# A change to a kernel

A Trainium2 kernel in Tile for eight cores. Each change is traced through the code before it is run; then its result is given, and at the end why.

## The inputs

From the reference program:

~~~python
D_MODEL = 1024
BATCH = 1
SEQ = 1024
DEPTH = 1
MLSTM_HEADS = 4
MLSTM_HEAD_DIM = 256
MLSTM_WIDTH = MLSTM_HEADS * MLSTM_HEAD_DIM
CONV_WIDTH = 4
CHUNK = 64
POOL_WINDOWS = (2, 4, 8, 16)
POOL_GROUPS = len(POOL_WINDOWS)
POOL_GROUP_DIM = 128
POOL_WIDTH = POOL_GROUPS * POOL_GROUP_DIM
N_BRANCHES = 2
D_FF = int(math.ceil((8 * D_MODEL / 3) / 256) * 256)
EPS = 1e-6
SPLIT_SIZES = (2 * MLSTM_WIDTH, MLSTM_WIDTH, MLSTM_WIDTH, MLSTM_HEADS, MLSTM_HEADS, POOL_WIDTH, N_BRANCHES * D_MODEL)
N_IN = sum(SPLIT_SIZES)
kernel_name = "hybrid_mlstm_pool_gated_block"
_drawn_inputs = setup_float32
def setup_float32(seed: int = 0) -> dict:
    key = jax.random.key(0)
    ks = jax.random.split(key, 20)
    nrm = lambda k, shape, scale: jax.random.normal(k, shape, jnp.float32) * scale
    return {
        "x": nrm(ks[0], (BATCH, SEQ, D_MODEL), 1.0),
        "norm1_g": 1.0 + nrm(ks[1], (DEPTH, D_MODEL), 0.02),
        "w_in": nrm(ks[2], (DEPTH, D_MODEL, N_IN), D_MODEL ** -0.5),
        "conv_qk": nrm(ks[3], (DEPTH, CONV_WIDTH, 2 * MLSTM_WIDTH), CONV_WIDTH ** -0.5),
        "b_igate": nrm(ks[4], (DEPTH, MLSTM_HEADS), 0.1),
        "b_fgate": jnp.tile(jnp.linspace(3.0, 6.0, MLSTM_HEADS, dtype=jnp.float32)[None], (DEPTH, 1))
                   + nrm(ks[5], (DEPTH, MLSTM_HEADS), 0.1),
        "mh_norm_g": 1.0 + nrm(ks[6], (DEPTH, MLSTM_WIDTH), 0.02),
        "w_pool": nrm(ks[7], (DEPTH, POOL_GROUPS, POOL_GROUP_DIM, POOL_GROUP_DIM), POOL_GROUP_DIM ** -0.5),
        "pool_scale": 1.0 + nrm(ks[8], (DEPTH, POOL_WIDTH), 0.1),
        "w_branch_a": nrm(ks[9], (DEPTH, MLSTM_WIDTH, D_MODEL), MLSTM_WIDTH ** -0.5),
        "w_branch_b": nrm(ks[10], (DEPTH, POOL_WIDTH, D_MODEL), POOL_WIDTH ** -0.5),
        "b_gate": nrm(ks[11], (DEPTH, N_BRANCHES * D_MODEL), 0.01),
        "w_out": nrm(ks[12], (DEPTH, D_MODEL, D_MODEL), D_MODEL ** -0.5),
        "norm2_g": 1.0 + nrm(ks[13], (DEPTH, D_MODEL), 0.02),
        "w_ffn_gate": nrm(ks[14], (DEPTH, D_MODEL, D_FF), D_MODEL ** -0.5),
        "w_ffn_up": nrm(ks[15], (DEPTH, D_MODEL, D_FF), D_MODEL ** -0.5),
        "w_ffn_down": nrm(ks[16], (DEPTH, D_FF, D_MODEL), D_FF ** -0.5),
        "final_norm_g": 1.0 + nrm(ks[17], (D_MODEL,), 0.02),
    }
def setup_float32(seed=0):
    import zlib
    import numpy as np
    out = dict(_drawn_inputs(seed))
    spreads = {}
    factors = {'norm1_g': 3.864,
     'b_igate': 64.0,
     'mh_norm_g': 8.0,
     'b_gate': 21.437,
     'norm2_g': 4.108,
     'final_norm_g': 8.251}
    for name, (base, spread) in spreads.items():
        noise = np.random.default_rng([zlib.crc32(name.encode()), seed]).standard_normal(out[name].shape)
        drawn = base * np.exp(spread * noise) if base else spread * noise
        out[name] = __import__('jax').numpy.asarray(drawn.astype(out[name].dtype))
    for name, factor in factors.items():
        out[name] = (out[name] * factor).astype(out[name].dtype)
    return out
def setup_inputs():
    return {k: jnp.asarray(v).astype(jnp.bfloat16) for k, v in setup_float32(0).items()}
~~~

## The kernel

This version passes the check below. Parts that the changes do not touch are left out, as marked.

~~~python
import numpy as np
from concourse import bass, mybir
from concourse.libnrt import (
    TRN2_NUM_CORES_PER_NODE,
    PhysicalAddress,
    get_dma_mask_from_physical,
    logical_to_physical_core_id,
)
from concourse.kernels.custom_comms.operand import DstId, remote_transfer
NODE = TRN2_NUM_CORES_PER_NODE
BF = mybir.dt.bfloat16
F32 = mybir.dt.float32
I32 = mybir.dt.int32
ALU = mybir.AluOpType
ACT = mybir.ActivationFunctionType
ET = mybir.EngineType
EPS = 1e-6
NEG = -1.0e30
LN64 = float(np.log(64.0))
LIMIT = 3
FC = [(0, 512), (512, 512), (1024, 384)]
def input_shard_spec():
    return {
        "b_igate": (None, ("core_a", "core_b")),
        "b_fgate": (None, ("core_a", "core_b")),
        "mh_norm_g": (None, ("core_a", "core_b")),
        "w_ffn_gate": (None, None, "hbm"),
        "w_ffn_up": (None, None, "hbm"),
        "w_ffn_down": (None, "hbm", None),
    }
def phys_by_rank(arm):
    base = arm.logical - arm.logical % 8
    return [
        logical_to_physical_core_id(base + r, arm.node_id_4, trn_type="TRN2")
        for r in range(8)
    ]
def split_mask(mask, share):
    eng = [e for e in range(16) if mask >> e & 1]
    out, at = [], 0
    for i in range(len(share)):
        k = round(len(eng) * sum(share[: i + 1]) / sum(share)) - at
        out.append(sum(1 << e for e in eng[at : at + k]))
        at += k
    return out
def pair_send(tc, cc, sem, moves, share=None):
    for arm in tc.SwitchCoreId([ET.Pool]):
        rank = arm.logical % 8
        to = phys_by_rank(arm)[rank ^ 1]
        pa = PhysicalAddress.from_phys(to)
        masks = split_mask(get_dma_mask_from_physical(arm.pa.phys, to), share or [1] * len(moves))
        cc.remote_dma_fused(
            [
                remote_transfer(
                    dst_ids=[DstId(rid=pa.rid, pnc=pa.pnc)],
                    dma_engine_mask=m,
                    remote_sem=sem.sem,
                    src=s,
                    dst=d,
                )
                for m, (s, d) in zip(masks, moves)
            ]
        )
    return 16
def gather_send(tc, cc, sem, src, dst_of):
    total = set()
    for arm in tc.SwitchCoreId([ET.Pool]):
        chip = phys_by_rank(arm)
        pa = PhysicalAddress.from_phys(chip[0])
        total.add(sum(get_dma_mask_from_physical(c, chip[0]).bit_count() for c in chip))
        cc.remote_dma_fused(
            [
                remote_transfer(
                    dst_ids=[DstId(rid=pa.rid, pnc=pa.pnc)],
                    dma_engine_mask=get_dma_mask_from_physical(arm.pa.phys, chip[0]),
                    remote_sem=sem.sem,
                    src=src,
                    dst=dst_of(arm.logical % 8),
                )
            ]
        )
    (inc,) = total
    return inc
def rsqrt16(eng, tmp, out, x):
    n = x.shape[-1]
    y, w, y1 = tmp[:, 0:n], tmp[:, n : 2 * n], tmp[:, 2 * n : 3 * n]
    eng.tensor_scalar(y.bitcast(I32), x.bitcast(I32), -0.5, 1597463007.0, ALU.mult, ALU.add)
    for seed, c, dst in ((y, -3.0, y1), (y1, -12.0, out)):
        if n == 1:
            eng.scalar_tensor_tensor(w, seed, x, seed, ALU.mult, ALU.mult)
        else:
            eng.tensor_tensor(w, seed, x, ALU.mult)
            eng.tensor_tensor(w, w, seed, ALU.mult)
        eng.scalar_tensor_tensor(dst, w, c, seed, ALU.add, ALU.mult)
def kernel(tc, ins, outs):
    nc = tc.nc
    out = outs[0]
    V, S, G, T, SP = nc.vector, nc.scalar, nc.gpsimd, nc.tensor, nc.sync
    x_d = ins["x"][0]
    w_in = ins["w_in"][0]
    with (
# ... lines 101 to 103 left out
        tc.psum_pool(name="pm", bufs=5) as pm,
        tc.psum_pool(name="pt", bufs=2) as pt,
        tc.psum_pool(name="ps", bufs=1) as ps,
        tc.manual_schedule(),
    ):
        def w2(shape, dt, name):
            return bp.tile(shape, dt, name=name, tag="w2", bufs=5)
        def bank(shape=(128, 512), name="mm"):
            return pm.tile(list(shape), F32, name="mm")
        xt = ap.tile([128, 8, 1024], BF, name="xt", tag="xt")
        wq = wp.tile([128, 8, 128], BF, name="wq", tag="q1")
        wk = wp.tile([128, 8, 128], BF, name="wk", tag="q2")
        wv = wp.tile([128, 8, 136], BF, name="wv", tag="q3")
        wo = wp.tile([128, 8, 2, 128], BF, name="wo", tag="q4")
        wgt = [wp.tile([128, 8, 512], BF, name=f"wgt{c}", tag=f"g{c}") for c in range(4)]
        wpi = wp.tile([128, 8, 512], BF, name="wpi", tag="g4")
        wpl = wp.tile([128, 4, 128], BF, name="wpl")
        wb = wp.tile([128, 4, 1024], BF, name="wb", tag="g5")
        wa = [wp.tile([128, 4, 1024], BF, name=f"wa{i}", tag=f"wa{i}") for i in range(2)]
        wou = [wp.tile([128, 4, 1024], BF, name=f"wou{i}", tag=f"wou{i}") for i in range(2)]
        def kview(ap_):
            return ap_.rearrange("(k p) c -> p k c", p=128)
        queue = []
        def ld(o, i):
            d = SP.dma_start(out=o, in_=i)
            if len(queue) >= LIMIT:
                tc.add_manual_dep(d.ins, queue[-LIMIT].ins.name,
                                  mybir.DependencyInfo(mybir.DependencyClass.Sync, mybir.DependencyReason.DATA),
                                  reason="prefetch depth")
            queue.append(d)
        idb = ap.tile([128, 128], BF, name="idb")
        idf = ap.tile([128, 128], F32, name="idf")
        def eye(t):
            G.memset(t[:], 1.0)
            G.affine_select(out=t[:], in_=t[:], compare_op=ALU.is_equal, fill=0.0, base=0,
                            pattern=[[-1, 128]], channel_multiplier=1)
        eye(idb)
        n1r = ap.tile([8, 128], BF, name="n1r")
        S.dma_start(out=n1r[:], in_=ins["norm1_g"][0].rearrange("(k p) -> k p", p=128))
        svc = ap.tile([8, 128], BF, name="svc")
# ... lines 144 to 147 left out
        SP.dma_start(out=wq[:], in_=kview(w_in[:, bass.ds(pid_s * 128, 128)]))
        SP.dma_start(out=wk[:], in_=kview(w_in[:, bass.ds(pid_s * 128 + 1024, 128)]))
        for b in range(4, 8):
            SP.dma_start(out=xt[:, b, :], in_=x_d[b * 128 : (b + 1) * 128, :])
        SP.dma_start(out=wv[:, :, 0:128], in_=kview(w_in[:, bass.ds(pid_s * 128 + 2048, 128)]))
        SP.dma_start(out=wv[:, :, 128:136], in_=kview(w_in[:, 4096:4104]))
# ... lines 154 to 171 left out
        sv = ap.tile([64, 128], BF, name="sv")
        G.memset(sv[:], 0.0)
        def rows(a):
            return a.rearrange("(k p) -> k p", p=128)
        cq = ins["conv_qk"][0]
        G.dma_start(out=svc[0:4, :], in_=cq[:, bass.ds(pid_g * 128, 128)])
        G.dma_start(out=svc[4:8, :], in_=cq[:, bass.ds(pid_g * 128 + 1024, 128)])
        eye(idf)
        onef = ap.tile([128, 128], F32, name="onef")
        G.memset(onef[:], 1.0)
        hT = ap.tile([128, 8, 1040], BF, name="hT", tag="hT")
        G.memset(hT[:, :, 0:16], 0.0)
        zq = ap.tile([128, 1027], BF, name="zq", tag="z0")
        zk = ap.tile([128, 1027], BF, name="zk", tag="z1")
        G.memset(zq[:, 0:3], 0.0)
        G.memset(zk[:, 0:3], 0.0)
        rsB = ap.tile([128, 1040], F32, name="rsB", tag="t4b")
        G.memset(rsB[:, 0:16], 0.0)
        bif = ap.tile([128, 2], BF, name="bif")
        G.dma_start(out=bif[:, 0:1], in_=ins["b_igate"][0:1, :].to_broadcast([128, 1]))
        G.dma_start(out=bif[:, 1:2], in_=ins["b_fgate"][0:1, :].to_broadcast([128, 1]))
        G.dma_start(out=sv[0:8, :], in_=rows(ins["norm2_g"][0]))
        G.dma_start(out=sv[8:12, :], in_=rows(ins["pool_scale"][0]))
        G.dma_start(out=sv[12:28, :], in_=rows(ins["b_gate"][0]))
        mh = rows(ins["mh_norm_g"][0])
        G.dma_start(out=sv[36:37, :], in_=mh[bass.ds(half_g, 1), :])
        G.dma_start(out=sv[37:38, :], in_=mh[bass.ds(1 - half_g, 1), :])
# ... lines 199 to 202 left out
        rc = ap.tile([128, 4, 128], F32, name="rc", tag="rc")
# ... lines 204 to 209 left out
        caus = ap.tile([128, 128], F32, name="caus")
        G.memset(caus[:], 0.0)
        G.affine_select(out=caus[:], in_=caus[:], compare_op=ALU.is_ge, fill=NEG, base=0,
                        pattern=[[1, 128]], channel_multiplier=-1)
        mask0 = ap.tile([128, 128], F32, name="mask0")
        mask1 = ap.tile([128, 128], F32, name="mask1")
        G.memset(mask0[:, 64:128], 0.0)
        G.memset(mask1[:, 0:64], NEG)
        stri = ap.tile([8, 8], F32, name="stri")
        G.memset(stri[:], 1.0)
        G.affine_select(out=stri[:], in_=stri[:], compare_op=ALU.is_gt, fill=0.0, base=0,
                        pattern=[[1, 8]], channel_multiplier=-1)
        ohe = ap.tile([8, 2, 4], F32, name="ohe")
# ... lines 223 to 226 left out
        ex = ap.tile([1, 8], F32, name="ex")
        G.memset(ex[:], 0.0)
        vf = ap.tile([128, 8, 257], BF, name="vf")
        G.memset(vf[:, :, 256:257], 1.0)
        kT = ap.tile([128, 2, 1024], BF, name="kT")
        vin = ap.tile([128, 2, 8, 128], BF, name="vin")
        q2 = ap.tile([128, 2, 512], BF, name="q2")
        hmT = ap.tile([128, 4, 2, 2, 64], BF, name="hmT")
        h2T = vin
        rB = ap.tile([128, 2, 128], F32, name="rB")
        prt = ap.tile([128, 1024], BF, name="prt")
        vec = ap.tile([128, 40], F32, name="vec")
        n1f = ap.tile([128, 8], F32, name="n1f")
        diag = ap.tile([128, 8, 128], BF, name="diag", tag="diag")
        ssq = ap.tile([128, 8], F32, name="ssq")
        rstd = ap.tile([128, 8], F32, name="rstd")
        rt = ap.tile([128, 12], F32, name="rt")
        qs = ap.tile([128, 512], BF, name="qs")
        zif = ap.tile([128, 8, 8], F32, name="zif")
        xo = ap.tile([128, 1024], BF, name="xo")
        def square(b):
            junk = w2([128, 1024], BF, "junk")
            S.activation(junk[:], xt[:, b, :], ACT.Square, scale=0.5, accum_out=ssq[:, b : b + 1])
        tps = {}
        def xpose(b):
            tps[b] = pt.tile([128, 8, 128], BF, name="tp")
            for k in range(8):
                T.transpose(tps[b][:, k, :], xt[:, b, k * 128 : (k + 1) * 128], idb[:])
        def hevac(b, ks=8):
            V.tensor_tensor(
                hT[:, 0:ks, 16 + b * 128 : 16 + (b + 1) * 128], tps[b][:, 0:ks],
                n1f[:, 0:ks].unsqueeze(2).to_broadcast([128, ks, 128]), ALU.mult)
            for k in range(ks, 8):
                S.activation(hT[:, k, 16 + b * 128 : 16 + (b + 1) * 128], tps[b][:, k], ACT.Copy, scale=n1f[:, k : k + 1])
        def rs_chain(hf):
            sl = slice(4 * hf, 4 * hf + 4)
            V.tensor_scalar(ssq[:, sl], ssq[:, sl], 256 * EPS, None, ALU.add)
            rsqrt16(V, rt[:], rstd[:, sl], ssq[:, sl])
        rps = {}
        def rs_bcast(hf):
            p = bank()
            for b in range(4):
                c = 4 * hf + b
                T.matmul(p[:, b * 128 : (b + 1) * 128], rstd[:, c : c + 1].to_broadcast([128, 128]), idf[:],
                         start=True, stop=True)
            rps[hf] = p
        def rs_copy(hf):
            S.copy(rsB[:, 16 + hf * 512 : 528 + hf * 512], rps[hf][:])
        zps = {}
        def proj(z, w, hf):
            p = bank()
            for k in range(8):
                T.matmul(p[:], w[:, k, :], hT[:, k, 16 + hf * 512 : 528 + hf * 512], start=(k == 0), stop=(k == 7))
            zps[z is zq, hf] = p
        def zevac(z, hf):
            V.tensor_tensor(z[:, 3 + hf * 512 : 515 + hf * 512], zps[z is zq, hf][:],
                            rsB[:, 16 + hf * 512 : 528 + hf * 512], ALU.mult)
        cps = {}
        def conv(z, hf):
            p = bank()
            o = 0 if z is zq else 4
            for j in range(4):
                T.matmul(p[:], diag[:, o + j, :], z[:, j + hf * 512 : j + hf * 512 + 512], start=(j == 0), stop=(j == 3))
            cps[z is zq, hf] = p
        ths = {}
        def ctanh(z, hf):
            th = w2([128, 512], BF, "th")
            S.activation(th[:], cps[z is zq, hf][:], ACT.Tanh, scale=0.5)
            ths[z is zq, hf] = th
        def csilu(z, hf):
            th, c = ths[z is zq, hf], cps[z is zq, hf]
            if z is zk:
                V.scalar_tensor_tensor(kT[:, 0, hf * 512 : hf * 512 + 512], th[:], 1.0, c[:], ALU.add, ALU.mult)
                return
            thv = th[:].rearrange("p (b h j) -> p b h j", b=4, h=2)
            cv_ = c[:].rearrange("p (b h j) -> p b h j", b=4, h=2)
            for dst, hh in ((qs[:], oth_v), (q2[:, 0, :], half_v)):
                V.scalar_tensor_tensor(
                    dst[:, hf * 256 : hf * 256 + 256].rearrange("p (b j) -> p b j", b=4),
                    thv[:, :, bass.ds(hh, 1), :].rearrange("p b h j -> p b (h j)"), 1.0,
                    cv_[:, :, bass.ds(hh, 1), :].rearrange("p b h j -> p b (h j)"), ALU.add, ALU.mult)
        vps = {}
        def vproj(b):
            p = bank((128, 2, 136))
            for e in range(2):
                for k in range(8):
                    c = 16 + (b + e) * 128
                    T.matmul(p[:, e, :], hT[:, k, c : c + 128], wv[:, k, :], start=(k == 0), stop=(k == 7))
            vps[b] = p
        def vif(b):
            V.tensor_copy(zif[:, b : b + 2, :], vps[b][:, :, 128:136])
        def vevac(b):
            for e in range(2):
                S.activation(vin[:, 0, b + e, :], vps[b][:, e, 0:128], ACT.Copy, scale=rstd[:, b + e : b + e + 1])
        warm_ps = ps.tile([128, 128], F32, name="sm")
        def warm(n):
            for _ in range(n):
                T.matmul(warm_ps[:], idb[:], idb[:], start=True, stop=True)
        warm(12)
        tn = pt.tile([128, 8], BF, name="tp")
# ... lines 327 to 334 left out
        tv = pt.tile([128, 8], BF, name="tp")
# ... lines 336 to 338 left out
        vcv = ap.tile([128, 8], F32, name="vcv")
# ... lines 340 to 353 left out
        square(7)
        proj(zk, wk, 0)
        hevac(6, 6)
        xpose(7)
        zevac(zq, 0)
        hevac(7, 4)
        zevac(zk, 0)
        pid_t = T.partition_id()
        half_t = T.snap(pid_t % 2, min_val=0, max_val=1)
        pid_v = V.partition_id()
        half_v = V.snap(pid_v % 2, min_val=0, max_val=1)
        oth_v = V.snap(1 - half_v, min_val=0, max_val=1)
        head_v = V.snap(pid_v // 2, min_val=0, max_val=3)
        rs_chain(1)
        vproj(0)
        vif(0)
        conv(zq, 0)
        vproj(2)
        vif(2)
        vevac(0)
        conv(zk, 0)
        vevac(2)
        ctanh(zq, 0)
        csilu(zq, 0)
        ctanh(zk, 0)
        csilu(zk, 0)
        vproj(4)
        vif(4)
        vproj(6)
        vif(6)
        tn = pt.tile([128, 64], BF, name="tp")
        T.transpose(tn[:], sv[:], idb[0:64, 0:64])
        G.tensor_copy(xo[:], xt[:, bass.ds(pid_g, 1), :].rearrange("p o c -> p (o c)"))
        ev = ap.tile([128, 8, 1024], BF, name="ev", tag="xt")
        with tc.collective(
            replica_groups=[list(range(8))],
            shared_outs=[kT[:], vin[:], q2[:], hmT[:], rB[:], prt[:], ev[:]],
            sems=9,
        ) as cc:
            li = ap.tile([128, 8], F32, name="li")
            ff = ap.tile([128, 8], F32, name="ff")
            bf32 = ap.tile([128, 2], F32, name="bf32")
            V.tensor_copy(bf32[:], bif[:])
            zv = zif[:].rearrange("p b c -> p c b")
            V.tensor_tensor(ff[:], zv[:, bass.ds(head_v + 4, 1), :].rearrange("p o b -> p (o b)"), rstd[:], ALU.mult)
            V.tensor_scalar(ff[:], ff[:], bf32[:, 1:2], None, ALU.add)
            na = ap.tile([128, 8], F32, name="na")
            V.scalar_tensor_tensor(na[:], ff[:], -1.0, ff[:], ALU.mult, ALU.min)
            S.activation(na[:], na[:], ACT.Exp)
            S.activation(na[:], na[:], ACT.Ln, bias=1.0)
            V.tensor_tensor(li[:], zv[:, bass.ds(head_v, 1), :].rearrange("p o b -> p (o b)"), rstd[:], ALU.mult)
            V.tensor_scalar(li[:], li[:], bf32[:, 0:1], None, ALU.add)
            rs_bcast(1)
            rs_copy(1)
            proj(zq, wq, 1)
            lf = ap.tile([128, 8], F32, name="lf")
            V.scalar_tensor_tensor(lf[:], ff[:], 0.0, na[:], ALU.min, ALU.subtract)
            vevac(4)
            vevac(6)
            smp = ps.tile([128, 512], F32, name="sm")
            p8 = smp[0:8, 0:256].rearrange("p (a b) -> p a b", a=2)
            pc, px, pcm, pgc = smp[0:8, 256:257], smp[0:1, 264:272], smp[0:8, 280:281], smp[:, 288:304]
            T.transpose(p8[:, 0, :], li[:], idf[:])
            T.transpose(p8[:, 1, :], lf[:], idf[:])
            zevac(zq, 1)
            g8 = ap.tile([8, 4, 128], F32, name="g8")
            V.tensor_tensor_scan(g8[:, 0, :], onef[0:8, :], p8[:, 1, :], 0.0, ALU.mult, ALU.add)
            proj(zk, wk, 1)
            T.matmul(pc, stri[:], g8[:, 0, 127:128], start=True, stop=True)
            B8, G8, M8 = g8[:, 1, :], g8[:, 2, :], g8[:, 3, :]
            V.tensor_scalar(B8, g8[:, 0, :], pc, None, ALU.add)
            V.tensor_tensor(G8, p8[:, 0, :], B8, ALU.subtract)
            V.tensor_tensor_scan(M8, G8, G8, 0.0, ALU.max, ALU.max)
            zevac(zk, 1)
            conv(zq, 1)
            ctanh(zq, 1)
            T.transpose(px, M8[:, 127:128], idf[0:8, 0:8])
            conv(zk, 1)
            ctanh(zk, 1)
            px_s = ap.tile([1, 8], F32, name="px_s")
            V.tensor_copy(px_s[:], px)
            V.tensor_tensor_scan(ex[:, 1:8], px_s[:, 0:7], px_s[:, 0:7], 0.0, ALU.max, ALU.max)
            csilu(zq, 1)
            V.tensor_copy(vec[:], tn[:, 0:40])
            so = ap.tile([128, 2, 512], BF, name="so", tag="so")
            mhf = ap.tile([128, 2], F32, name="mhf")
            V.tensor_scalar(mhf[:], vec[:, 36:38], 0.5, None, ALU.mult)
            hv = hT[:, :, 16:1040].rearrange("p k (b h j) -> p k b h j", b=8, h=2)
            rv = rsB[:, 16:1040].rearrange("p (b h j) -> p b h j", b=8, h=2)
            ops = []
            def oproj(dt):
                p = bank()
                for k in range(8):
                    T.matmul(p[:].rearrange("p (b j) -> p b j", b=8), wo[:, k, dt, :],
                             hv[:, k, :, bass.ds(half_t, 1), :].rearrange("p b h j -> p b (h j)"),
                             start=(k == 0), stop=(k == 7))
                ops.append(p)
            obs = {}
            def ogate_mul(dt):
                ob = w2([128, 512], F32, "ob")
                V.tensor_tensor(ob[:].rearrange("p (b j) -> p b j", b=8), ops[dt][:].rearrange("p (b j) -> p b j", b=8),
                                rv[:, :, bass.ds(half_v, 1), :].rearrange("p b h j -> p b (h j)"), ALU.mult)
                obs[dt] = ob
            def ogate_tanh(dt):
                S.activation(so[:, dt, :], obs[dt][:], ACT.Tanh, scale=0.5)
            def ogate_fin(dt):
                V.tensor_scalar(so[:, dt, :], so[:, dt, :], 1.0, mhf[:, dt : dt + 1], ALU.add, ALU.mult)
            gt = ap.tile([128, 16, 128], BF, name="gt", tag="t4a")
            bgh = ap.tile([128, 16], F32, name="bgh")
            V.tensor_scalar(bgh[:], vec[:, 12:28], 0.5, None, ALU.mult)
            def gate_mm(c, e, pool=pm):
                p = pool.tile([128, 2, 128], F32, name="tp" if pool is pt else "mm")
                for m in (2 * e, 2 * e + 1):
                    for k in range(8):
                        T.matmul(p[:, m % 2, :], wgt[c][:, k, m * 128 : (m + 1) * 128], hTo[:, k, 16:144],
                                 start=(k == 0), stop=(k == 7))
                for m in (2 * e, 2 * e + 1):
                    S.activation(gt[:, 4 * c + m, :], p[:, m % 2, :], ACT.Tanh, scale=0.5,
                                 bias=bgh[:, 4 * c + m : 4 * c + m + 1])
            pT = ap.tile([128, 4, 144], F32, name="pT")
            def pool_mm(g0):
                p = bank((128, 2, 144))
                for g in (g0, g0 + 1):
                    for k in range(8):
                        T.matmul(p[:, g - g0, :], wpi[:, k, g * 128 : (g + 1) * 128], hTo[:, k, :],
                                 start=(k == 0), stop=(k == 7))
                S.copy(pT[:, g0 : g0 + 2, :], p[:])
            pd = ap.tile([128, 4, 128], BF, name="pd")
            def pool_window():
                lv = [ap.tile([128, 4, 144], F32, name=f"pl{i}", tag=f"z{i}") for i in range(2)]
                src = pT
                lo = 1
                for i, st in enumerate((1, 2, 4, 8)):
# ... lines 487 to 489 left out
                    lo = 2 * lo + 1
                pw = w2([128, 4, 128], F32, "pw")
                for i in range(2):
                    G.tensor_tensor(pw[:, i::2, :], lv[i][:, i::2, 16:], rc[:, i::2, :], ALU.mult)
                G.tensor_tensor(pd[:], pw[:], pT[:, :, 16:], ALU.subtract)
            csilu(zk, 1)
            inc = pair_send(tc, cc, cc.sems[0], [
                (kT[:, 0, :], kT[:, 1, :]),
                (vin[:, 0, :, :].rearrange("p a b -> p (a b)"), vin[:, 1, :, :].rearrange("p a b -> p (a b)")),
                (qs[:], q2[:, 1, :]),
            ], share=[3, 3, 2])
            cc.wait_inc(cc.sems[0], inc, acquire=[kT[:, 1, :], vin[:, 1], q2[:, 1, :]])
            T.matmul(pcm, ex[:], onef[0:1, 0:1], start=True, stop=True)
            oproj(0)
            V.tensor_scalar(M8, M8, pcm, None, ALU.max)
            own = ap.tile([8, 2, 64], F32, name="own")
            V.tensor_scalar(own[:, 0, :], M8[:, bass.ds(half_v * 64, 64)], -1.0, None, ALU.mult)
            V.scalar_tensor_tensor(own[:, 1, :], B8[:, bass.ds(half_v * 64, 64)], -1.0, own[:, 0, :],
                                   ALU.mult, ALU.add)
            S.activation(own[:, 1, :], own[:, 1, :], ACT.Exp)
            hTo = ap.tile([128, 8, 144], BF, name="hTo")
            V.tensor_tensor(hTo[:], hT[:, :, bass.ds(pid_v * 128, 144)],
                            rsB[:, bass.ds(pid_v * 128, 144)].unsqueeze(1).to_broadcast([128, 8, 144]), ALU.mult)
            T.transpose(pgc[:, 0:8], G8, idf[0:8, 0:8])
            pnm = bank()
            for b in range(8):
                T.matmul(pnm[:, b * 64 : (b + 1) * 64], idf[0:8, b : b + 1].to_broadcast([8, 128]), own[:, 0, :],
                         start=True, stop=True)
            for b in range(2):
                T.matmul(pgc[b * 64 : b * 64 + 64, 8:12], own[:, 1, :], ohe[:, b, :], start=True, stop=True)
            oproj(1)
            ogate_mul(0)
            for m in (mask0[:, 0:64], mask1[:, 64:128]):
                V.tensor_copy(m, caus[:, bass.ds(half_v * 64, 64)])
            gcol = ap.tile([128, 8], F32, name="gcol")
            V.tensor_scalar(gcol[:], pgc[:, 0:8], -LN64, None, ALU.add)
            nm = ap.tile([128, 512], F32, name="nm", tag="nm")
            nmd = ap.tile([128, 2, 512], F32, name="nmd", tag="t4c")
            def masked(par, mk):
                V.tensor_tensor(
                    nmd[:, par, :].rearrange("p (i c) -> p i c", i=4),
                    pnm[:].rearrange("p (i c) -> p i c", i=4),
                    mk[:].unsqueeze(1).to_broadcast([128, 4, 128]), ALU.add)
            masked(0, mask0)
            V.tensor_copy(nm[:], pnm[:])
            masked(1, mask1)
            thr = ap.tile([128, 4], F32, name="thr")
            V.tensor_copy(thr[:], pgc[:, 8:12])
            ogate_mul(1)
            P = ap.tile([128, 8, 512], BF, name="P", tag="P")
            def dmat(j):
                i0 = j // 2
                S.activation(P[:, j, 128 * i0 : 128 * i0 + 128], nmd[:, j % 2, 128 * i0 : 128 * i0 + 128], ACT.Exp,
                             bias=gcol[:, j : j + 1])
                if i0 < 3:
                    S.activation(P[:, j, 128 * i0 + 128 :], nm[:, 128 * i0 + 128 :], ACT.Exp, bias=gcol[:, j : j + 1])
# ... lines 546 to 558 left out
            snd = wp.tile([128, 8, 2, 64], BF, name="snd", tag="q3")
            dm = ap.tile([128, 4], F32, name="dm")
            dn = ap.tile([128, 4], F32, name="dn")
            sm4 = ap.tile([128, 4], F32, name="sm4")
            rr = ap.tile([128, 4], F32, name="rr")
            sps, pv = {}, {}
            def smm(j):
                i0 = j // 2
                n = 512 - 128 * i0
                s = bank()
                for dt in range(2):
                    T.matmul(s[:, 0:n], kT[:, dt, j * 128 : (j + 1) * 128], q2[:, dt, 128 * i0 :],
                             start=(dt == 0), stop=(dt == 1))
                V.tensor_tensor(P[:, j, 128 * i0 :], s[:, 0:n], P[:, j, 128 * i0 :], ALU.mult)
            def pvmm(i):
                o = bank((128, 257))
                for jj in range(2 * i + 2):
                    T.matmul(o[:], P[:, jj, 128 * i : 128 * i + 128], vf[:, jj, :],
                             start=(jj == 0), stop=(jj == 2 * i + 1))
                pv[i] = o
                V.tensor_copy(dm[:, i : i + 1], o[:, 256:257])
                jk = w2([128, 256], F32, "jk")
                S.activation(jk[:], o[:, 0:256], ACT.Square, accum_out=sm4[:, i : i + 1])
            hma = ap.tile([128, 2, 2, 256], BF, name="hma", tag="diag")
            def hnorm():
                V.scalar_tensor_tensor(dn[:], dm[:], -1.0, thr[:], ALU.mult, ALU.max)
                V.tensor_tensor(dn[:], dn[:], dm[:], ALU.max)
                V.tensor_tensor(dn[:], dn[:], dn[:], ALU.mult)
                V.scalar_tensor_tensor(dn[:], dn[:], 256 * EPS, sm4[:], ALU.mult, ALU.add)
                rsqrt16(V, rt[:], rr[:], dn[:])
                for i in (0, 2):
                    V.tensor_scalar(hma[:, i // 2, 0, :], pv[i][:, 0:256], rr[:, i : i + 1], None, ALU.mult)
                    S.activation(hma[:, i // 2, 1, :], pv[i + 1][:, 0:256], ACT.Copy, scale=rr[:, i + 1 : i + 2])
            def hsend(i):
                tp = pt.tile([128, 2, 2, 128], BF, name="tp")
                for dt in range(2):
                    for e in range(2):
                        T.transpose(tp[:, dt, e, :], hma[:, i // 2, e, dt * 128 : dt * 128 + 128], idb[:])
                for dt, at in ((0, half_v), (1, oth_v)):
                    V.tensor_tensor(
                        snd[:, 2 * i : 2 * i + 4, bass.ds(at, 1), :].rearrange("p b o j -> p b (o j)"),
                        tp[:, dt].rearrange("p e (b j) -> p (e b) j", b=2),
                        so[:, dt, 128 * i : 128 * i + 256].rearrange("p (b j) -> p b j", b=4), ALU.mult)
            smm(0)
            smm(1)
            gate_mm(0, 0, pt)
            smm(2)
            smm(3)
            pvmm(0)
            gate_mm(0, 1, pt)
            smm(4)
            smm(5)
            pvmm(1)
            gate_mm(1, 0, pt)
            smm(6)
            smm(7)
            pvmm(2)
            gate_mm(1, 1, pt)
            pvmm(3)
            ogate_fin(0)
            ogate_fin(1)
            hnorm()
            gate_mm(2, 0)
            gate_mm(2, 1)
            gate_mm(3, 0)
            hsend(0)
            hsend(2)
            inc = cc.remote_dma_broadcast_einops(
                hmT[:].rearrange("p h f t j -> p (h f) (t j)"), snd[:].rearrange("p s t j -> p s (t j)"),
                remote_sem=cc.sems[1], rearrange="R p S f -> S p R f")
            cc.wait_inc(cc.sems[1], inc, acquire=[hmT[:]])
            py = pt.tile([128, 4, 128], F32, name="tp")
            for g in range(4):
                T.matmul(py[:, g, :], wpl[:, g, :], pd[:, g, :], start=True, stop=True)
            yT = ap.tile([128, 4, 128], BF, name="yT")
            V.tensor_tensor(yT[:], py[:], vec[:, 8:12].unsqueeze(2).to_broadcast([128, 4, 128]), ALU.mult)
            gate_mm(3, 1)
            hmK = kT[:, 0, :]
            hk = hmK.rearrange("p (h t f j) -> p h t f j", h=4, t=2, f=2)
            V.tensor_copy(hk[:, :, 0], hmT[:, :, :, 0, :])
            V.tensor_copy(hk[:, :, 1], hmT[:, :, :, 1, :])
            mb = ap.tile([128, 8, 128], F32, name="mb", tag="t4b")
            for c in range(2):
                p = bank((128, 4, 128))
                for m in range(4):
                    for g in range(4):
                        T.matmul(p[:, m, :], wb[:, g, (4 * c + m) * 128 : (4 * c + m + 1) * 128], yT[:, g, :],
                                 start=(g == 0), stop=(g == 3))
                V.scalar_tensor_tensor(mb[:, 4 * c : 4 * c + 4, :], gt[:, 8 + 4 * c : 12 + 4 * c, :], 1.0, p[:],
                                       ALU.add, ALU.mult)
            pid0 = nc.partition_id()
            wf = []
            for i, (c0, cn) in enumerate(FC):
                row = []
                for e, n in enumerate(("w_ffn_gate", "w_ffn_up")):
                    t = wp.tile([128, 8, cn], BF, name=f"wf{e}{i}", tag=f"g{2 * i + e}")
                    for h in range(2):
                        ld(t[:, 4 * h : 4 * h + 4], kview(ins[n][0][:, c0 : c0 + cn])[:, 4 * h : 4 * h + 4])
                    row.append(t)
                wf.append(row)
            wfd = ap.tile([128, 11, 1024], BF, name="wfd", tag="hT")
            fd = kview(ins["w_ffn_down"][0])
            for a, b in ((0, 2), (2, 4), (4, 6), (6, 8), (8, 11)):
                ld(wfd[:, a:b], fd[:, a:b])
            fng = ap.tile([128, 1024], BF, name="fng", tag="rc")
            ld(fng[:], ins["final_norm_g"][None, :].to_broadcast([128, 1024]))
            mixT = wp.tile([128, 8, 128], BF, name="mixT", tag="q1")
            for c in range(2):
                p = bank((128, 4, 128))
                for m in range(4):
                    for k in (0, 2, 4, 6, 1, 3, 5, 7):
                        T.matmul(p[:, m, :], wa[k // 4][:, k % 4, (4 * c + m) * 128 : (4 * c + m + 1) * 128],
                                 hmK[:, k * 128 : (k + 1) * 128], start=(k == 0), stop=(k == 7))
                ma = w2([128, 4, 128], F32, "ma")
                V.scalar_tensor_tensor(ma[:], gt[:, 4 * c : 4 * c + 4, :], 1.0, p[:], ALU.add, ALU.mult)
                V.tensor_tensor(mixT[:, 4 * c : 4 * c + 4, :], ma[:], mb[:, 4 * c : 4 * c + 4, :], ALU.add)
            x2 = wp.tile([128, 1024], F32, name="x2", tag="q4")
            x2b = wp.tile([128, 1024], BF, name="x2b", tag="q2")
            ss2 = ap.tile([128, 4], F32, name="ss2")
            wps = [bank(), bank()]
            tp = pt.tile([128, 8, 128], BF, name="tp")
            def wout(c):
                for k in range(8):
                    T.matmul(wps[c][:], mixT[:, k, :], wou[k // 4][:, k % 4, c * 512 : (c + 1) * 512],
                             start=(k == 0), stop=(k == 7))
                sl = slice(c * 512, (c + 1) * 512)
                V.scalar_tensor_tensor(x2b[:, sl], wps[c][:], 0.5, xo[:, sl], ALU.mult, ALU.add)
                junk = w2([128, 512], BF, "junk2")
                S.activation(junk[:], x2b[:, sl], ACT.Square, scale=0.5, accum_out=ss2[:, c : c + 1])
            def x2t(c):
                for k in range(4 * c, 4 * c + 4):
                    T.transpose(tp[:, k, :], x2b[:, k * 128 : (k + 1) * 128], idb[:])
                V.tensor_tensor(h2T[:, 0, 4 * c : 4 * c + 4], tp[:, 4 * c : 4 * c + 4],
                                vec[:, 4 * c : 4 * c + 4].unsqueeze(2).to_broadcast([128, 4, 128]), ALU.mult)
            act = ap.tile([128, 2, 11, 128], BF, name="act", tag="P")
            pp0 = [bank((128, 4, 128)) for _ in range(2)]
            def chunk0(ks):
                for e in range(2):
                    for m in range(4):
                        for k in ks:
                            T.matmul(pp0[e][:, m, :], wf[0][e][:, k, m * 128 : (m + 1) * 128], h2T[:, 0, k, :],
                                     start=(k == 0 and m == 0), stop=(k == 7 and m == 3))
            wout(0)
            wout(1)
            x2t(0)
            x2t(1)
            inc = pair_send(tc, cc, cc.sems[2], [
                (h2T[:, 0].rearrange("p k c -> p (k c)"), h2T[:, 1].rearrange("p k c -> p (k c)"))])
            cc.wait_inc(cc.sems[2], inc, acquire=[h2T[:, 1]])
            for c in range(2):
                sl = slice(c * 512, (c + 1) * 512)
                V.scalar_tensor_tensor(x2[:, sl], wps[c][:], 0.5, xo[:, sl], ALU.mult, ALU.add)
            V.scalar_tensor_tensor(ss2[:, 2:3], ss2[:, 0:1], 256 * EPS, ss2[:, 1:2], ALU.add, ALU.add)
            rsqrt16(V, rt[:], ss2[:, 3:4], ss2[:, 2:3])
            chunk0(range(4))
            chunk0(range(4, 8))
            pr = ps.tile([128, 128], F32, name="sm")
            T.matmul(pr[:], ss2[:, 3:4].to_broadcast([128, 128]), idf[:], start=True, stop=True)
            V.tensor_copy(rB[:, 0, :], pr[:])
            inc = pair_send(tc, cc, cc.sems[8], [(rB[:, 0, :], rB[:, 1, :])])
            cc.wait_inc(cc.sems[8], inc, acquire=[rB[:, 1, :]])
            for ci, (c0, cn) in enumerate(FC):
                n = cn // 128
                m0 = c0 // 128
                for g in range(2):
                    pp = pp0
                    if (ci, g) != (0, 0):
                        pp = [bank((128, 4, 128)) for _ in range(2)]
                        for e in range(2):
                            for m in range(n):
                                for k in range(8):
                                    T.matmul(pp[e][:, m, :], wf[ci][e][:, k, m * 128 : (m + 1) * 128], h2T[:, g, k, :],
                                             start=(k == 0), stop=(k == 7))
                    r_ = rB[:, g : g + 1, :].to_broadcast([128, n, 128])
                    zr = w2([128, 4, 128], F32, "zr")
                    V.tensor_tensor(zr[:, 0:n], pp[0][:, 0:n], r_, ALU.mult)
                    sg = w2([128, 4, 128], F32, "sg")
                    S.activation(sg[:, 0:n], zr[:, 0:n], ACT.Silu)
                    ur = w2([128, 4, 128], F32, "ur")
                    V.tensor_tensor(ur[:, 0:n], pp[1][:, 0:n], r_, ALU.mult)
                    V.tensor_tensor(act[:, g, m0 : m0 + n, :], sg[:, 0:n], ur[:, 0:n], ALU.mult)
            y = ap.tile([128, 1024], F32, name="y", tag="t4c")
            yg = ap.tile([128, 1024], F32, name="yg", tag="t4a")
            ssf = ap.tile([128, 4], F32, name="ssf")
            pso = ap.tile([128, 1024], BF, name="pso", tag="so")
            dps = [bank(), bank()]
            for c, ks in ((0, range(8)), (1, range(8)), (0, range(8, 11)), (1, range(8, 11))):
                for k in ks:
                    T.matmul(dps[c][:], act[:, 1, k, :], wfd[:, k, c * 512 : (c + 1) * 512],
                             start=(k == 0), stop=(k == 10))
            S.copy(pso[:, 0:512], dps[0][:])
            V.tensor_copy(pso[:, 512:1024], dps[1][:])
            inc = pair_send(tc, cc, cc.sems[3], [(pso[:], prt[:])])
            cc.wait_inc(cc.sems[3], inc, acquire=[prt[:]])
            V.tensor_tensor(x2[:], x2[:], prt[:], ALU.add)
            for c in range(2):
                sl = slice(c * 512, (c + 1) * 512)
                p = bank()
                for k in range(11):
                    T.matmul(p[:], act[:, 0, k, :], wfd[:, k, sl], start=(k == 0), stop=(k == 10))
                V.tensor_tensor(y[:, sl], p[:], x2[:, sl], ALU.add)
                junk = w2([128, 512], BF, "junk2")
                S.activation(junk[:], y[:, sl], ACT.Square, scale=0.5, accum_out=ssf[:, c : c + 1])
                V.tensor_tensor(yg[:, sl], y[:, sl], fng[:, sl], ALU.mult)
            V.scalar_tensor_tensor(ssf[:, 2:3], ssf[:, 0:1], 256 * EPS, ssf[:, 1:2], ALU.add, ALU.add)
            rsqrt16(V, rt[:], ssf[:, 3:4], ssf[:, 2:3])
            yo = ap.tile([128, 1024], BF, name="yo", tag="nm")
            n_in = []
            for c in range(4):
                sl = slice(c * 256, (c + 1) * 256)
                if c % 2 == 0:
                    V.tensor_scalar(yo[:, sl], yg[:, sl], ssf[:, 3:4], None, ALU.mult)
                else:
                    S.activation(yo[:, sl], yg[:, sl], ACT.Copy, scale=ssf[:, 3:4])
                n_in.append(gather_send(tc, cc, cc.sems[4 + c], yo[:, sl], lambda r, sl=sl: ev[:, r, sl]))
            with tc.If(pid0 == 0):
                for c in range(4):
                    sl = slice(c * 256, (c + 1) * 256)
                    cc.wait_inc(cc.sems[4 + c], n_in[c], acquire=[ev[:, :, sl]])
                    SP.dma_start(out=out[0].rearrange("(r p) f -> p r f", r=8)[:, :, sl], in_=ev[:, :, sl])
~~~

## The check

Each version is built for the chip and then run in the instruction-level simulator with its race detector on. The run must end, and the outputs must be finite and agree with the reference within bounds. A version can fail by a data race, a semaphore race, a deadlock, NaN or inf, wrong values, a read of memory that it has not written, or a refusal by the build. The simulator fills memory that was never written with NaN and refuses most reads of bytes that still belong to an earlier tile. Tile gives a tile its slot at its first write; tiles of one tag take their slots in the order in which the code first writes them, while other ready work may be reordered; a deadlock over slots is found when the kernel is built.

## Change 1, to the kernel above

~~~diff
--- before.py
+++ after.py
@@ -65,8 +65,10 @@
     total = set()
     for arm in tc.SwitchCoreId([ET.Pool]):
         chip = phys_by_rank(arm)
+        total.add(sum(get_dma_mask_from_physical(c, chip[0]).bit_count() for c in chip[1:]))
+        if arm.logical % 8 == 0:
+            continue
         pa = PhysicalAddress.from_phys(chip[0])
-        total.add(sum(get_dma_mask_from_physical(c, chip[0]).bit_count() for c in chip))
         cc.remote_dma_fused(
             [
                 remote_transfer(
@@ -241,8 +243,10 @@
         ssq = ap.tile([128, 8], F32, name="ssq")
         rstd = ap.tile([128, 8], F32, name="rstd")
         rt = ap.tile([128, 12], F32, name="rt")
+        rhl = ap.tile([128, 2, 8], BF, name="rhl")
         qs = ap.tile([128, 512], BF, name="qs")
         zif = ap.tile([128, 8, 8], F32, name="zif")
+        cw0 = [ap.tile([128, 512], F32, name=f"cw{i}", tag=("nm", "P")[i]) for i in range(2)]
         xo = ap.tile([128, 1024], BF, name="xo")
         def square(b):
             junk = w2([128, 1024], BF, "junk")
@@ -262,13 +266,15 @@
             sl = slice(4 * hf, 4 * hf + 4)
             V.tensor_scalar(ssq[:, sl], ssq[:, sl], 256 * EPS, None, ALU.add)
             rsqrt16(V, rt[:], rstd[:, sl], ssq[:, sl])
+            V.tensor_copy(rhl[:, 0, sl], rstd[:, sl])
+            V.tensor_tensor(rhl[:, 1, sl], rstd[:, sl], rhl[:, 0, sl], ALU.subtract)
         rps = {}
         def rs_bcast(hf):
             p = bank()
             for b in range(4):
-                c = 4 * hf + b
-                T.matmul(p[:, b * 128 : (b + 1) * 128], rstd[:, c : c + 1].to_broadcast([128, 128]), idf[:],
-                         start=True, stop=True)
+                for e in range(2):
+                    T.matmul(p[:, b * 128 : (b + 1) * 128], rhl[:, e, 4 * hf + b : 4 * hf + b + 1].to_broadcast([128, 128]),
+                             idb[:], start=(e == 0), stop=(e == 1))
             rps[hf] = p
         def rs_copy(hf):
             S.copy(rsB[:, 16 + hf * 512 : 528 + hf * 512], rps[hf][:])
@@ -288,6 +294,13 @@
             for j in range(4):
                 T.matmul(p[:], diag[:, o + j, :], z[:, j + hf * 512 : j + hf * 512 + 512], start=(j == 0), stop=(j == 3))
             cps[z is zq, hf] = p
+        def conv_pool(z):
+            c = cw0[z is zq]
+            o = 0 if z is zq else 4
+            G.tensor_scalar(c[:], z[:, 0:512], vcv[:, o : o + 1], None, ALU.mult)
+            for j in range(1, 4):
+                G.scalar_tensor_tensor(c[:], z[:, j : j + 512], vcv[:, o + j : o + j + 1], c[:], ALU.mult, ALU.add)
+            cps[z is zq, 0] = c
         ths = {}
         def ctanh(z, hf):
             th = w2([128, 512], BF, "th")
@@ -365,18 +378,14 @@
         oth_v = V.snap(1 - half_v, min_val=0, max_val=1)
         head_v = V.snap(pid_v // 2, min_val=0, max_val=3)
         rs_chain(1)
+        conv_pool(zq)
+        conv_pool(zk)
         vproj(0)
         vif(0)
-        conv(zq, 0)
         vproj(2)
         vif(2)
         vevac(0)
-        conv(zk, 0)
         vevac(2)
-        ctanh(zq, 0)
-        csilu(zq, 0)
-        ctanh(zk, 0)
-        csilu(zk, 0)
         vproj(4)
         vif(4)
         vproj(6)
@@ -408,6 +417,8 @@
             proj(zq, wq, 1)
             lf = ap.tile([128, 8], F32, name="lf")
             V.scalar_tensor_tensor(lf[:], ff[:], 0.0, na[:], ALU.min, ALU.subtract)
+            ctanh(zq, 0)
+            csilu(zq, 0)
             vevac(4)
             vevac(6)
             smp = ps.tile([128, 512], F32, name="sm")
@@ -425,6 +436,8 @@
             V.tensor_tensor(G8, p8[:, 0, :], B8, ALU.subtract)
             V.tensor_tensor_scan(M8, G8, G8, 0.0, ALU.max, ALU.max)
             zevac(zk, 1)
+            ctanh(zk, 0)
+            csilu(zk, 0)
             conv(zq, 1)
             ctanh(zq, 1)
             T.transpose(px, M8[:, 127:128], idf[0:8, 0:8])
@@ -510,6 +523,7 @@
             hTo = ap.tile([128, 8, 144], BF, name="hTo")
             V.tensor_tensor(hTo[:], hT[:, :, bass.ds(pid_v * 128, 144)],
                             rsB[:, bass.ds(pid_v * 128, 144)].unsqueeze(1).to_broadcast([128, 8, 144]), ALU.mult)
+            oproj(1)
             T.transpose(pgc[:, 0:8], G8, idf[0:8, 0:8])
             pnm = bank()
             for b in range(8):
@@ -517,7 +531,6 @@
                          start=True, stop=True)
             for b in range(2):
                 T.matmul(pgc[b * 64 : b * 64 + 64, 8:12], own[:, 1, :], ohe[:, b, :], start=True, stop=True)
-            oproj(1)
             ogate_mul(0)
             for m in (mask0[:, 0:64], mask1[:, 64:128]):
                 V.tensor_copy(m, caus[:, bass.ds(half_v * 64, 64)])
@@ -618,9 +631,9 @@
             ogate_fin(0)
             ogate_fin(1)
             hnorm()
-            gate_mm(2, 0)
-            gate_mm(2, 1)
-            gate_mm(3, 0)
+            gate_mm(2, 0, pt)
+            gate_mm(2, 1, pt)
+            gate_mm(3, 0, pt)
             hsend(0)
             hsend(2)
             inc = cc.remote_dma_broadcast_einops(
@@ -663,20 +676,19 @@
             fng = ap.tile([128, 1024], BF, name="fng", tag="rc")
             ld(fng[:], ins["final_norm_g"][None, :].to_broadcast([128, 1024]))
             mixT = wp.tile([128, 8, 128], BF, name="mixT", tag="q1")
-            for c in range(2):
-                p = bank((128, 4, 128))
-                for m in range(4):
+            for c in range(4):
+                p = bank((128, 2, 128))
+                for m in range(2):
                     for k in (0, 2, 4, 6, 1, 3, 5, 7):
-                        T.matmul(p[:, m, :], wa[k // 4][:, k % 4, (4 * c + m) * 128 : (4 * c + m + 1) * 128],
+                        T.matmul(p[:, m, :], wa[k // 4][:, k % 4, (2 * c + m) * 128 : (2 * c + m + 1) * 128],
                                  hmK[:, k * 128 : (k + 1) * 128], start=(k == 0), stop=(k == 7))
-                ma = w2([128, 4, 128], F32, "ma")
-                V.scalar_tensor_tensor(ma[:], gt[:, 4 * c : 4 * c + 4, :], 1.0, p[:], ALU.add, ALU.mult)
-                V.tensor_tensor(mixT[:, 4 * c : 4 * c + 4, :], ma[:], mb[:, 4 * c : 4 * c + 4, :], ALU.add)
+                ma = w2([128, 2, 128], F32, "ma")
+                V.scalar_tensor_tensor(ma[:], gt[:, 2 * c : 2 * c + 2, :], 1.0, p[:], ALU.add, ALU.mult)
+                V.tensor_tensor(mixT[:, 2 * c : 2 * c + 2, :], ma[:], mb[:, 2 * c : 2 * c + 2, :], ALU.add)
             x2 = wp.tile([128, 1024], F32, name="x2", tag="q4")
             x2b = wp.tile([128, 1024], BF, name="x2b", tag="q2")
             ss2 = ap.tile([128, 4], F32, name="ss2")
             wps = [bank(), bank()]
-            tp = pt.tile([128, 8, 128], BF, name="tp")
             def wout(c):
                 for k in range(8):
                     T.matmul(wps[c][:], mixT[:, k, :], wou[k // 4][:, k % 4, c * 512 : (c + 1) * 512],
@@ -686,9 +698,10 @@
                 junk = w2([128, 512], BF, "junk2")
                 S.activation(junk[:], x2b[:, sl], ACT.Square, scale=0.5, accum_out=ss2[:, c : c + 1])
             def x2t(c):
-                for k in range(4 * c, 4 * c + 4):
-                    T.transpose(tp[:, k, :], x2b[:, k * 128 : (k + 1) * 128], idb[:])
-                V.tensor_tensor(h2T[:, 0, 4 * c : 4 * c + 4], tp[:, 4 * c : 4 * c + 4],
+                tp = pt.tile([128, 4, 128], BF, name="tp")
+                for k in range(4):
+                    T.transpose(tp[:, k, :], x2b[:, (4 * c + k) * 128 : (4 * c + k + 1) * 128], idb[:])
+                V.tensor_tensor(h2T[:, 0, 4 * c : 4 * c + 4], tp[:],
                                 vec[:, 4 * c : 4 * c + 4].unsqueeze(2).to_broadcast([128, 4, 128]), ALU.mult)
             act = ap.tile([128, 2, 11, 128], BF, name="act", tag="P")
             pp0 = [bank((128, 4, 128)) for _ in range(2)]
@@ -751,28 +764,32 @@
             inc = pair_send(tc, cc, cc.sems[3], [(pso[:], prt[:])])
             cc.wait_inc(cc.sems[3], inc, acquire=[prt[:]])
             V.tensor_tensor(x2[:], x2[:], prt[:], ALU.add)
-            for c in range(2):
-                sl = slice(c * 512, (c + 1) * 512)
+            for n, (c0, cn) in enumerate(((0, 512), (512, 256), (768, 256))):
+                sl = slice(c0, c0 + cn)
                 p = bank()
                 for k in range(11):
-                    T.matmul(p[:], act[:, 0, k, :], wfd[:, k, sl], start=(k == 0), stop=(k == 10))
-                V.tensor_tensor(y[:, sl], p[:], x2[:, sl], ALU.add)
+                    T.matmul(p[:, 0:cn], act[:, 0, k, :], wfd[:, k, sl], start=(k == 0), stop=(k == 10))
+                V.tensor_tensor(y[:, sl], p[:, 0:cn], x2[:, sl], ALU.add)
                 junk = w2([128, 512], BF, "junk2")
-                S.activation(junk[:], y[:, sl], ACT.Square, scale=0.5, accum_out=ssf[:, c : c + 1])
+                S.activation(junk[:, 0:cn], y[:, sl], ACT.Square, scale=1.0 / 32, accum_out=ssf[:, n : n + 1])
                 V.tensor_tensor(yg[:, sl], y[:, sl], fng[:, sl], ALU.mult)
-            V.scalar_tensor_tensor(ssf[:, 2:3], ssf[:, 0:1], 256 * EPS, ssf[:, 1:2], ALU.add, ALU.add)
-            rsqrt16(V, rt[:], ssf[:, 3:4], ssf[:, 2:3])
+                if n == 1:
+                    V.scalar_tensor_tensor(ssf[:, 3:4], ssf[:, 0:1], EPS, ssf[:, 1:2], ALU.add, ALU.add)
+            S.activation(rt[:, 0:1], ssf[:, 2:3], ACT.Sqrt, bias=ssf[:, 3:4])
+            V.reciprocal(rt[:, 1:2], rt[:, 0:1])
             yo = ap.tile([128, 1024], BF, name="yo", tag="nm")
             n_in = []
             for c in range(4):
                 sl = slice(c * 256, (c + 1) * 256)
-                if c % 2 == 0:
-                    V.tensor_scalar(yo[:, sl], yg[:, sl], ssf[:, 3:4], None, ALU.mult)
+                if c != 1:
+                    V.tensor_scalar(yo[:, sl], yg[:, sl], rt[:, 1:2], None, ALU.mult)
                 else:
-                    S.activation(yo[:, sl], yg[:, sl], ACT.Copy, scale=ssf[:, 3:4])
+                    S.activation(yo[:, sl], yg[:, sl], ACT.Copy, scale=rt[:, 1:2])
                 n_in.append(gather_send(tc, cc, cc.sems[4 + c], yo[:, sl], lambda r, sl=sl: ev[:, r, sl]))
             with tc.If(pid0 == 0):
+                ov = out[0].rearrange("(r p) f -> p r f", r=8)
+                S.dma_start(out=ov[:, 0, :], in_=yo[:])
                 for c in range(4):
                     sl = slice(c * 256, (c + 1) * 256)
-                    cc.wait_inc(cc.sems[4 + c], n_in[c], acquire=[ev[:, :, sl]])
-                    SP.dma_start(out=out[0].rearrange("(r p) f -> p r f", r=8)[:, :, sl], in_=ev[:, :, sl])
+                    cc.wait_inc(cc.sems[4 + c], n_in[c], acquire=[ev[:, 1:8, sl]])
+                    SP.dma_start(out=ov[:, 1:8, sl], in_=ev[:, 1:8, sl])
~~~

### Trace

**Step 1. Hunks in order.**
- `gather_send`: `total` counts `chip[1:]`; rank 0 skips its send. Semaphores 4 to 7.
- New `rhl` [128,2,8] BF; `cw0` [128,512] F32 twice, tags `nm` and `P`.
- `rs_chain` splits `rstd` into two BF parts; `rs_bcast` uses two BF matmuls per 128 columns.
- `conv_pool` on GpSimd replaces `conv(z, 0)`; `ctanh`/`csilu` of half 0 move into the collective.
- `oproj(1)` moves above the `pgc` transpose and `pnm`.
- `gate_mm(2,0)`, `(2,1)`, `(3,0)` move to `pt`.
- The mix loop takes four banks of [128,2,128]; `x2t` gets a `tp` per call.
- The final block uses widths 512, 256, 256, with `ACT.Sqrt` and `reciprocal`.
- `yo` is split three to one over Vector and Scalar; rank 0 stores its own rows from `yo`.

**Step 2. Gather counts.** Does the wait still match the increments? Senders are ranks 1 to 7, each with its mask to `chip[0]`. The sum over `chip[1:]` is exactly those bits. `total.add` stands before `continue`, so all arms contribute, and the set stays single as long as the seven-term sum is chip-independent. The old eight-term unpacking only showed that for eight terms. The seven-term sum differs by the self mask, a core to itself on the same chip position; no printed line suggests it varies. Each c has its own semaphore, with one sender per row slice, so no other increment can meet a wait.

**Step 3. Rows of `ev`.** Row 0 is no longer written. Is it read? The acquire and the DMA both take `ev[:, 1:8, sl]`. Rank 0's rows come from `S.dma_start(out=ov[:, 0, :], in_=yo[:])`. `yo` has all four 256-column slices written by V and S before that, and Tile tracks them. `xo` is block `pid_g`, so on rank 0 it is output rows 0 to 127, which is `ov[:, 0, :]`. DRAM regions are disjoint. Output and `yo` are used as BF just as `ev` was, so no cast on a Scalar-issued DMA arises.

**Step 4. `rhl` and the broadcast.** Columns `sl` of both planes are written at the end of each `rs_chain`, before `rs_bcast` of that half in program terms; the calls for half 0 lie in left-out lines. hi plus lo keeps about 16 bits of `rstd`. In the matmul, out[m,n] = sum over k of rhl[k]·idb[k,n] = rhl[n], as wanted. Do the start flags hurt? For b=0: e=0 clears the bank's bits and writes columns 0 to 127; e=1 adds where they are set. b=1, e=0 clears the bits again but not data, and block 0 is already complete. b=3 ends the same way. Groups are sequential, so nothing partial is lost.

**Step 5. `conv_pool` values.** For `zq`, c = z[:,0:512]·vcv[:,0], then j=1 reads z[:,1:513], and j=3 reads z[:,3:515]. Columns 0 to 2 are the memset; 3 to 514 are `zevac(zq, 0)`, printed earlier. `zk` uses columns 4 to 7 of `vcv`, and `zevac(zk, 0)` is also earlier. `svc` rows 0 to 3 are q taps and rows 4 to 7 k taps. The writes of `vcv` and `diag` are left out, so their equality is not shown, but the name and [128,8] shape fit the transposed `svc`.

**Step 6. Legality on GpSimd.** Operands are SBUF only: `z`, `vcv`, `cw0`. There is no PSUM operand. The Trainium skill's GPSIMD page warns that consecutive Pool instructions do not synchronise cores; here each partition reads only itself, and Tile tracks the dependency. Whether `scalar_tensor_tensor` is accepted on this engine is not stated by the skill; `rsqrt16` takes an `eng` argument, but printed calls pass V. This remains the main open risk.

**Step 7. `cw0` slots.** `cw0[z is zq]` gives tag `P` to zq and `nm` to zk. Tag `P` order: `cw0[1]`, `P`, `act`. Tag `nm`: `cw0[0]`, `nm`, `yo`. Sizes are 2 KiB in slots of 8 KiB and 2 KiB, so no growth. The last readers, `csilu(zq,0)` and `csilu(zk,0)`, precede `nm` and `dmat` in every queue. Could they wait on those? They need Pool's convolution and the tanh, not `nm` or `dmat`. No cycle.

**Step 8. Queue order around the move.** S: Exp, Ln, `rs_copy(1)`, `ctanh(zq,0)`, `vevac(4)`. V: `lf`, `csilu(zq,0)`, `zevac(zq,1)`. `ctanh` waits on Pool, which waits on earlier V evacuations. `vevac(4)` releases the bank for a later convolution. With five `pm` slots: v0, v2, v4, v6, rs1, then zq1 takes v0's slot or an older one, zk1 v2's, and conv zq1, conv zk1, oproj0, oproj1 and pnm take those freed by rs1, v4, v6, zq1 and zk1. All those releases are issued earlier. `q2`, `qs` and `kT` are written before the `pair_send` that follows `csilu(zk, 1)`, and half 1 was already written inside the collective.

**Step 9. `pt` rotation.** Two slots: gates (1,0), (1,1), (2,0), (2,1), (3,0), then two `hsend` tiles, `py`, and two `x2t` tiles. Each gate tile is freed by its own tanh, issued directly behind it. The S instructions of (2,0), (2,1) and (3,0) sit after hnorm's copies, which need only `pv` and V. Does hnorm need a later gate? No. For `x2t`, c=1 reads `x2b` columns 512 to 1023 and writes `h2T` 4 to 7. It closes.

**Step 10. Mix loop.** c=0 covers blocks 0,1; c=3 covers 6,7. Every slice of `gt`, `mb` and `mixT` matches. Four transient banks are freed by the V instruction behind each; then `wps` holds two and `pp0` two of five.

**Step 11. Final norm.** Scale 1/32 makes the square y²/1024, so the three accumulators sum to the mean. `ssf[:,3]` = ssf0 + EPS + ssf1 at n=1, after both are written; Sqrt adds `ssf[:,2]` with that as bias; the reciprocal gives 1/sqrt(mean+EPS). Old: 16/sqrt(256(mean+EPS)), the same number. The skill advises exactly a Vector reciprocal instead of the faulty table functions; Sqrt's measured error, 58 ULP, is negligible. Banks: `dps` two plus three is five.

**Step 12. Weighing.** No printed line gives a race, cycle, unwritten read or wrong value. The riskiest new access is `cw0` in the slots of `P` and `nm`, closed by `csilu(zk, 0)` standing before `nm` and `dmat`. The remaining doubt is acceptance of the GpSimd `scalar_tensor_tensor`. The forecast is a pass.

Verdict before the run: it passes the check (chance of passing: 80 in 100).

### Result

The version was refused by the build.

~~~text
ValueError: I-438: Engine Pool is invalid for TensorScalarPtr instruction. Must be DVE. A scalar_tensor_tensor runs only on the Vector engine (DVE), and the compiler refuses the program. Use nc.vector.scalar_tensor_tensor
~~~

## Trying a fix

Step 6 names this risk, and step 12 repeats it: the GpSimd `scalar_tensor_tensor` in `conv_pool` is the TensorScalarPtr that I-438 refuses on Pool. The repair must keep the convolution there without per-partition scalar operands. Broadcast multiplies and adds supply that, in the form `pool_window` already uses.

~~~diff
--- before.py
+++ after.py
@@ -298,7 +298,9 @@
             c = cw0[z is zq]
             o = 0 if z is zq else 4
-            G.tensor_scalar(c[:], z[:, 0:512], vcv[:, o : o + 1], None, ALU.mult)
+            t = w2([128, 512], F32, "cpt")
+            G.tensor_tensor(c[:], z[:, 0:512], vcv[:, o : o + 1].to_broadcast([128, 512]), ALU.mult)
             for j in range(1, 4):
-                G.scalar_tensor_tensor(c[:], z[:, j : j + 512], vcv[:, o + j : o + j + 1], c[:], ALU.mult, ALU.add)
+                G.tensor_tensor(t[:], z[:, j : j + 512], vcv[:, o + j : o + j + 1].to_broadcast([128, 512]), ALU.mult)
+                G.tensor_tensor(c[:], c[:], t[:], ALU.add)
             cps[z is zq, 0] = c
         ths = {}
~~~

Pool then receives only `tensor_tensor`, and the fp32 tap sums are kept. The two product tiles take 2 KiB `w2` slots, no larger than existing ones, and Pool alone releases them before later tanh tiles need them, so no cycle is seen. New risks are a bf16 by fp32 multiply on Pool and left-out users of `w2`. The build stopped early, so the seven-term gather total and other reordered parts are still untested. Chance of passing: 77 in 100.

The patched version passed the check.

The pass confirms that Pool takes the broadcast `tensor_tensor` form; nothing ran on a chip. The patch cures the fault and keeps the convolution on Pool, using a `w2` slot for each of its two product tiles until Pool has read them, and running seven instructions per tensor for four. "must keep the convolution there" is false: Vector takes `scalar_tensor_tensor`. No run tested `G.tensor_scalar` alone, so it is not shown that a repair has to do "without per-partition scalar operands"; the message refuses only `scalar_tensor_tensor`. "in the form `pool_window` already uses" overstates: its printed calls have no broadcast operand and no add.

## Why change 1 failed

The rule comes from the message: a `scalar_tensor_tensor` "runs only on the Vector engine (DVE)". SBUF-only operands do not help, because the restriction is on the instruction and its engine. The old kernel did this half with `conv(zq, 0)` and `conv(zk, 0)` on TensorE, and its printed `scalar_tensor_tensor` calls were on `V` or through `rsqrt16(V, ...)`.

On a chip. The build refuses this version, so no program exists and nothing reaches a chip.

The trace in hindsight. Step 6 stopped short and step 12 went wrong. Step 6 reached the right instruction and called it "the main open risk", yet step 12 still forecast a pass and named the `cw0` slots as the riskiest new access. On whether Pool accepts the instruction, step 6 established only that the operands are in SBUF, and noted that `rsqrt16` has an `eng` parameter. A parameter shows nothing when every printed call passes `V`. In the printed kernel before the change, GpSimd compute calls are only operations such as `tensor_tensor`, `tensor_copy`, `memset` and `affine_select`, and each `scalar_tensor_tensor` goes to Vector. That was a warning.

Step 11 overstates too. The Trainium skill's ScalarE page advises the reciprocal followed by a `Sqrt` ACTIVATE; the code takes `ACT.Sqrt` first, then `V.reciprocal`. The 58 ULP was measured only over [1,2), with a generation budget of 65536. The patched version keeps these lines and passed. Step 2 closes the constancy of the seven-sender sum on "no printed line suggests it varies", which is no proof; the patched version keeps that sum, and its build and run passed with it.

To carry over. When a change moves work to GpSimd, check each instruction's own engine restriction as well as its operands' memory: a `scalar_tensor_tensor` is refused there. An engine argument in a helper is evidence only for the engines actually passed.
